# A change to a kernel

A Trainium2 kernel in raw Bass. Each change is traced through the code before it is run; then its result is given, and at the end why.

## The inputs

From the reference program:

~~~python
D_MODEL = 1024
BATCH = 1
SEQ = 2048
DEPTH = 1
GRID_W = 64
CTX_LEN = 256
DN_HEADS = 4
DN_HEAD_DIM = 128
DN_WIDTH = DN_HEADS * DN_HEAD_DIM
DN_CHUNK = 64
DN_CONV_W = 3
HY_WIDTH = 256
HY_BANDS = 16
HY_EMB = 1 + 2 * HY_BANDS
HY_ORDER = 64
HY_CONV_W = 3
HY_TARGET = 1e-2
HY_FAST = 0.3
HY_SLOW = 1.5
SC_WIDTH = 256
SC_CONV_W = 3
N_BRANCH = 3
A_COLS = 4 * DN_WIDTH + 4 * DN_HEADS
B_OFF = A_COLS
C_OFF = B_OFF + 3 * HY_WIDTH
G_OFF = C_OFF + 3 * SC_WIDTH
N_IN = G_OFF + N_BRANCH * D_MODEL
N_EXPERTS = 16
CAPACITY_FACTOR = 2
EXPERT_FF = 768
NORM_EPS = 1e-6
kernel_name = "hybrid_deltanet_hyena_shortconv_ecmoe_diffusion"
~~~

The reference program's inputs, by name, type and shape:

~~~text
x: float32 [1, 2048, 1024]
c: float32 [1, 1024]
ctx: float32 [1, 256, 1024]
c_ctx: float32 [1024]
ada_w: float32 [1, 1024, 6144]
ada_b: float32 [1, 6144]
norm1_g: float32 [1, 1024]
norm2_g: float32 [1, 1024]
w_in: float32 [1, 1024, 6672]
dn_conv_w: float32 [1, 3, 1536]
dn_a_log: float32 [1, 2, 4]
dn_dt_bias: float32 [1, 2, 4]
dn_norm_g: float32 [1, 128]
hy_conv_w: float32 [1, 3, 768]
hy_conv_b: float32 [1, 768]
hy_w1: float32 [1, 33, 64]
hy_b1: float32 [1, 64]
hy_w2: float32 [1, 64, 64]
hy_b2: float32 [1, 64]
hy_w3: float32 [1, 64, 512]
hy_freq: float32 [1, 64]
hy_d_bias: float32 [1, 256]
sc_conv_w: float32 [1, 3, 256]
w_branch_a: float32 [1, 512, 1024]
w_branch_b: float32 [1, 256, 1024]
w_branch_c: float32 [1, 256, 1024]
w_out: float32 [1, 1024, 1024]
router_w: float32 [1, 1024, 16]
exp_w_gate: float32 [1, 16, 1024, 768]
exp_w_up: float32 [1, 16, 1024, 768]
exp_w_down: float32 [1, 16, 768, 1024]
final_norm_g: float32 [1024]
~~~

## The kernel

This version passes the check below. Parts that the changes do not touch are left out, as marked.

~~~python
import math
from contextlib import ExitStack
import numpy as np
import concourse.bass as bass
from concourse import mybir
F32 = mybir.dt.float32
U32 = mybir.dt.uint32
ALU = mybir.AluOpType
ACT = mybir.ActivationFunctionType
AXX = mybir.AxisListType.X
ds = bass.ds
P = 128
D = 1024
KD = D // P
SEQ, CTX = 2048, 256
# ... lines 16 to 19 left out
HEADS, HD = 4, 128
DNW = HEADS * HD
A_COLS = 4 * DNW + 4 * HEADS
# ... lines 23 to 26 left out
NCH = 20
STEPS = (CTX + SEQ) // P
# ... lines 29 to 34 left out
NE, CAP, FF = 16, 256, 768
# ... lines 36 to 74 left out
    none, last = np.zeros((FN, FK)), np.where(n2 % 2 == 0, 1.0, -1.0)
# ... lines 76 to 93 left out
    earlier = lambda half: ((p[:, None, None] % NE == e) & (p[:, None, None] // NE + 8 * half < t)).reshape(P, 17 * NE)
# ... lines 95 to 99 left out
    return {"t_tri": f(tri), "t_lv": f(lv), "t_zero": f(np.zeros((P, BLK // 2))), "t_eye": f(np.eye(P)), "t_fa": f(fa), "t_g": f(gm),
            "t_fd": f(fd), "t_feat": f(feats), "t_win": f(win2), "t_rt": f(rt)}
def build(nc, A, out, stop=99):
    scr = lambda name, shape: nc.dram_tensor(name, shape, F32).ap()
# ... lines 104 to 109 stand in the diff
    fa_d = scr("fa_d", (2, FK, 2, FN, HW))
    fb_d = scr("fb_d", (FK, 2, FN, HW))
    mg_d = scr("mg_d", (KD, P, SEQ))
    cr_d = scr("cr_d", (4, NCH * 4, P))
    mod_d = scr("mod_d", (1, 4 * D))
    x1_d, h2_d = scr("x1_d", (SEQ, D)), scr("h2_d", (SEQ, D + NE))
    with ExitStack() as top:
# ... lines 117 to 124 left out
        def sbt(stack, name, shape, dt=F32):
            return stack.enter_context(nc.sbuf_tensor(name, shape, dt))
# ... lines 127 to 137 left out
        aff = sbt(top, "aff", [P, SEQ // P, NE])
# ... lines 139 to 145 left out
        dst = top.enter_context(ExitStack())
        raw_d0 = dst.enter_context(nc.sbuf_tensor("raw_d0", [P, KD, 2 * P], F32, side="right"))
        raw_in0, img_ok = sem("raw_in0_d"), sem("img_ok")
        with ExitStack() as st:
# ... lines 150 to 159 left out
            ada_in, ada_mm, mrow_ok, m_tr, gain_ok = [sem(f"ada_in{b}") for b in range(4)], sem("ada_mm"), sem("mrow_ok"), sem("m_tr"), sem("gain_ok")
            v_chain, cols_ok, sil_e, sil_ok = sem("v_chain_m"), sem("cols_ok"), sem("sil_e"), sem("sil_ok")
            w_zero, mw_in, f_in, win_in, f_st = sem("w_zero"), sem("mw_in"), [sem("f_in0"), sem("f_in1")], [sem("win_in0"), sem("win_in1")], [sem("f_st0"), sem("f_st1")]
            l_mm, l_arg, l_sin, l3_mm, l3_ok, f_ch = sem("l_mm"), sem("l_arg"), sem("l_sin"), sem("l3_mm"), sem("l3_ok"), sem("f_ch")
            x_in, ss_ok, e_ok, rstd_ok, xn_dve, xn_act = [sem(f"x_in{g}") for g in range(len(groups))], sem("ss_ok"), sem("e_ok_b"), sem("rstd_ok"), sem("xn_dve"), sem("xn_act")
# ... lines 165 to 168 left out
            squares_to = lambda g: sum(t for t, _, _ in groups[:g + 1])
# ... lines 170 to 173 left out
            with nc.Block() as block:
                @block.sync
                def _(sp):
# ... lines 177 to 179 left out
                    sp.dma_start(cb[:, :, :], A["ctx"][0].rearrange("(j p) c -> p j c", p=P)).then_inc(x_in[0], 16)
                    for g in range(1, 5):
                        sp.wait_ge(ada_mm, g)
                        sp.dma_start(rows_of(g), A["x"][0, (g - 1) * TW:g * TW, :].rearrange("(j p) c -> p j c", p=P)).then_inc(x_in[g], 16)
                    sp.dma_start(raw_d0[:, :, :], A["w_in"][0, :, 0:2 * P].rearrange("(k p) c -> p k c", p=P)).then_inc(raw_in0, 16)
                @block.gpsimd
                def _(pool):
# ... lines 187 to 192 left out
                    def load_feat(p):
                        for v in range(2):
                            c = 2 * p + v
                            pool.dma_start(feat[33 * v:33 * v + 33, p, :], A["t_feat"][:, c * TW:(c + 1) * TW]).then_inc(f_in[p], 16)
# ... lines 197 to 216 left out
                def _(act):
# ... lines 218 to 238 left out
                    def squares(g):
                        act.wait_ge(x_in[g], 16)
# ... lines 241 to 250 left out
                    def scaled(g):
                        tiles = groups[g][0]
                        act.wait_ge(rstd_ok, g + 1)
                        for j in range(tiles // 2, tiles):
                            last = act.activation(rows_of(g)[:, j, :], rows_of(g)[:, j, :], ACT.Copy, scale=ss[:, g, j:j + 1])
# ... lines 256 to 290 left out
                def _(dve):
# ... lines 292 to 324 left out
                    def mod_row(b):
                        dve.wait_ge(ada_mm, b + 1)
                        if b >= 2:
                            dve.wait_ge(m_tr, b - 1)
# ... lines 329 to 339 left out
                    dve.wait_ge(m_tr, 4)
# ... lines 341 to 373 left out
                def _(pe):
# ... lines 375 to 378 left out
                    def layer1(p):
                        pe.wait_ge(f_in[p], 32)
# ... lines 381 to 397 left out
                    def mod_turn(b):
# ... lines 399 to 401 left out
                        last.then_inc(m_tr, 1)
# ... lines 403 to 436 left out
        beta = sbt(gst, "beta", [P, NCH, 8])
# ... lines 438 to 467 left out
        with ExitStack() as st:
# ... lines 469 to 527 left out
            with ExitStack():
                @block.sync
                def _(sp):
# ... lines 531 to 534 left out
                    def store(g):
# ... lines 536 to 542 left out
                        if kind != 2:
                            dst = (qT_d, kT_d, None, sz_d)[kind]
# ... lines 545 to 547 left out
                        if kind in (1, 2):
                            r = turn_no[g]
                            dst = (None, kN_d, vN_d)[kind]
# ... lines 551 to 719 left out
                def _(act):
                    act.preload_act_table_set("natural_log_exp_and_others")
                    def kept(dst, bank, mm, used, ok, Q):
# ... lines 723 to 725 left out
                        act.activation(dst[:, :], bank[:, :], ACT.Copy).then_inc(ok, 1)
                    def gate_values():
                        act.wait_ge(gd, 3)
                        act.activation(beta[:, :, :], beta[:, :, :], ACT.Exp, scale=-1.0).then_inc(ga, 1)
# ... lines 730 to 735 left out
                    def gate_exps():
                        act.wait_ge(sums_mm, 1)
                        for i, dst in enumerate((egc, egc, erest, erest, etot, etot)):
                            d = i % 2
                            act.activation(dst[:, :, d * 4:d * 4 + 4], Y[:, i * 80:(i + 1) * 80].rearrange("p (c h) -> p c h", h=4),
                                           ACT.Exp).then_inc(sums_ok, 1)
                        for d in range(2):
                            act.activation(ncum[:, :, d * 4:d * 4 + 4], Y[:, d * 80:(d + 1) * 80].rearrange("p (c h) -> p c h", h=4),
                                           ACT.Copy, scale=-1.0).then_inc(sums_ok, 1)
                    def gate_rows_of_sums():
                        act.wait_ge(sums_mm, 2)
                        act.activation(gT_all[:, 0, :], Y[0:NCH * 4, :], ACT.Copy).then_inc(sums_ok, 1)
                    def context(Q):
# ... lines 749 to 752 left out
                        act.activation(cx[:, :, :].rearrange("p r t -> p (r t)"), Y[:, :], ACT.Copy).then_inc(cx_ok, 1)
                    def centre(g):
# ... lines 755 to 763 left out
                        if kind < 3:
                            col = R_DNW + 12 + kind * 4 + h
                            act.activation(tmp[:, g % TB, 0:w], source(g)[:, 0:w], ACT.Copy, scale=cols[:, col:col + 1]).then_inc(conv1, 1)
                        else:
                            act.activation(tmp[:, g % TB, 0:w], source(g)[:, 0:w], ACT.Copy).then_inc(conv1, 1)
# ... lines 769 to 789 left out
                    def to_nat(g):
# ... lines 791 to 794 left out
                        act.activation(nat[:, r % NTB, 0:w], PS[6 + r % 2][:, 0:w], ACT.Copy).then_inc(nat_ok, 1)
# ... lines 796 to 807 left out
                    def gate_rows(n):
# ... lines 809 to 812 left out
                        act.activation(gT[0:16, n % 2, 0:w], PS[6 + n % 2][0:16, 0:w], ACT.Copy).then_inc(rows_cp, 1)
# ... lines 814 to 854 left out
                def _(dve):
# ... lines 856 to 940 left out
                    over = lambda v: v[:, :].unsqueeze(1).to_broadcast([P, NCH, 8])
                    def gate_inputs():
                        dve.wait_ge(gates_tr, len(gate_groups))
                        link(dve.tensor_copy(gl[:, 0:STEPS, :].rearrange("p c g -> p (c g)"), PS[5][:, 0:STEPS * 16]))
                        link(dve.tensor_copy(gl[:, STEPS:NCH, :], gl[:, 0:2, :]))
                        link(dve.tensor_scalar_max(beta[:, :, :], gl[:, :, 0:8], CLAMP))
                        dve.wait_ge(gw_in, 48)
                        link(dve.tensor_tensor(gx[:, :, :], gl[:, :, 8:16], over(dtb), ALU.add))
                    def gate_values():
                        dve.wait_ge(ga, 1)
                        link(dve.tensor_scalar_add(beta[:, :, :], beta[:, :, :], 1.0))
                        link(dve.reciprocal(beta[:, :, :], beta[:, :, :]))
# ... lines 953 to 1005 left out
        dst.close()
# ... lines 1007 to 1012 left out
        with ExitStack() as st:
            NL = len(LEVELS)
            AHEAD, DEEP = 4, 5
            lv = sbt(st, "lv", [P, NL, P])
            big = lambda name, n: sbt(st, name, [P, n, HEADS, P])
            kF, qF = [raw_h[:, i].rearrange("p k c -> p (k c)").rearrange("p (r d h t) -> p r d h t", r=2, d=2, t=P) for i in range(2)]
            AT6, Nc, N2 = big("AT", 6), big("Nc", AHEAD), sbt(st, "N2", [P, HEADS, P])
            AT4 = hTc[:, :, :].rearrange("p k c -> p (k c)").rearrange("p (n h t) -> p n h t", n=4, t=P)
            at_bufs = [AT4[:, n] for n in range(4)] + [AT6[:, n] for n in range(6)]
            CR, R, S, O, TTF = big("CR", 2), big("R", 2), big("S", 2), sbt(st, "O", [P, 2, 2, HEADS, P]), big("TTF", 2)
            kT, qT, kN, vN, T = [sbt(st, n, [P, 2, 2, HEADS, P]) for n in ("kT", "qT", "kN", "vN", "T")]
            V = big("V", 2)
            E1, Tq, TTm = [sbt(st, n, [P, HEADS, P]) for n in ("E1", "Tq", "TTm")]
            Tb = sbt(st, "Tb", [P, 2, 2, 256])
            negc = sbt(st, "negc", [P, NCH, 8])
            shared = gm[:, :, :].rearrange("p k c -> p (k c)")
# ... lines 1029 to 1034 stand in the diff
            at_ok, n_ok, nc_ok, inv, neg_ok = sem("at_ok"), sem("n_ok"), sem("nc_ok"), sem("inv"), sem("neg_ok")
            P_mm, P_ok, U_mm, up_ok, T_tr, TT_ok = sem("P_mm"), sem("P_ok"), sem("U_mm"), sem("up_ok"), sem("T_tr"), sem("TT_ok")
            Tq_ok, F_tr, fin_ok = sem("Tq_ok"), sem("F_tr"), sem("fin_ok")
            kd_ok, k_mm, q_mm, o1_ok, r_ok = sem("kd_ok"), sem("k_mm"), sem("q_mm"), sem("o1_ok"), sem("r_ok")
            TR_mm, v_ok, upd_mm, out_mm, sx_ok, s_ok, o_ok = sem("TR_mm"), sem("v_ok"), sem("upd_mm"), sem("out_mm"), sem("sx_ok"), sem("s_ok"), sem("o_ok")
            heads = range(HEADS)
            b4 = lambda bank: PS[bank][:, :].rearrange("p (h c) -> p h c", c=P)
            mask4 = lambda m: m.unsqueeze(1).to_broadcast([P, HEADS, P])
            def mixed(v, b, h, n, first):
                at = v[:, first, h, :]
# ... lines 1045 to 1050 stand in the diff
            column = lambda v, s, d, h: v[:, chunk(s, d), d * 4 + h:d * 4 + h + 1]
            attn = lambda s, d: at_bufs[s % DEEP * 2 + d]
            cum_rows = lambda f, d: attn(f, d) if f < 2 else R[:, d] if f == 3 else CR[:, d]
            cum_sem = lambda f: cr_in[f // 2 if f < AHEAD else f % 2]
            cum_loads = lambda f: 64 if f < AHEAD else 64 + 32 * ((f - AHEAD) // 2 + 1)
# ... lines 1056 to 1085 left out
            def front_bank(f, what):
                if f >= AHEAD:
                    return 3
                return ((0, 4, 5, 2, 3), (0, 4, 5, 2, 3), (0, 0, 1, 6, 7), (0, 4, 5, 6, 7))[f][what]
            with ExitStack():
                @block.sync
                def _(sp):
# ... lines 1093 to 1106 stand in the diff
                    def load_sums(f):
                        for d in range(2):
                            if f >= AHEAD:
                                sp.wait_ge(Em_ok, nth(0 if f == AHEAD else f - 1, d))
                            sp.dma_start(cum_rows(f, d), sums_of(f, d).rearrange("h t -> (h t)").unsqueeze(0).to_broadcast([P, HEADS * P])).then_inc(cum_sem(f), 16)
                    def load_keys(s):
                        for d in range(2):
                            if s >= 2:
                                sp.wait_ge(q_mm, nth(s - 2, d))
                            sp.dma_start(kT[:, s % 2, d], chunked(kT_d, s, d)).then_inc(ldk[s % 2], 16)
                            sp.dma_start(qT[:, s % 2, d], chunked(qT_d, s, d)).then_inc(ldk[s % 2], 16)
                    def load_values(s):
                        for d in range(2):
                            if s >= 2:
# ... lines 1121 to 1126 stand in the diff
                    def load_blocks(b):
                        for w in range(2):
                            f = 2 * b + w
                            sp.wait_ge(nc_st[w], 16 * (b + 1))
# ... lines 1131 to 1149 left out
                    def store_output(s):
                        for d in range(2):
                            sp.wait_ge(o_ok, nth(s, d))
                            sp.dma_start(chunked(o_d[d], s, d), O[:, s % 2, d]).then_inc(o_st[s % 2], 16)
# ... lines 1154 to 1180 left out
                    load_blocks(1)
                    load_sums(4)
                    load_front(4)
# ... lines 1184 to 1189 stand in the diff
                        if s % 2 and s + 2 < STEPS:
                            load_inverse(s + 2)
                        if s + AHEAD + 1 < STEPS:
                            load_sums(s + AHEAD + 1)
# ... lines 1194 to 1199 stand in the diff
                            store_blocks((s + 2) // 2)
                            load_inverse(s + 2)
# ... lines 1202 to 1208 stand in the diff
                    sp.wait_ge(raw_h_in, 32)
                    sp.wait_ge(g_in, 16)
                    for r in range(2):
                        sp.wait_ge(o_st[r], 32 * (STEPS // 2))
                @block.tensor
                def _(pe):
                    def mm4(bank, lhsT, rhs):
                        for h in heads:
                            last = pe.matmul(b4(bank)[:, h, :], lhsT[:, h, :], rhs[:, h, :], start=True, stop=True)
                        return last
                    def key_product(f, d):
                        pe.wait_ge(ldf[f % 2], 64 * (f // 2 + 1))
                        if f == 0:
                            pe.wait_ge(rn1, len(normed_units))
                        elif f == 2:
                            pe.wait_ge(conv1, NG)
                            pe.wait_ge(conv3, len(conv_units))
                        elif f < AHEAD:
# ... lines 1227 to 1234 stand in the diff
                            pe.wait_ge((c11_ok, c12_ok)[d], NQ)
                        elif f == 2:
                            pe.wait_ge(nat_ok, len(turned_units))
                        elif f < AHEAD:
# ... lines 1239 to 1246 stand in the diff
                        if l == 0:
                            pe.wait_ge(t_in[m % 2], 16 * (m // 2 + 1))
                            pe.wait_ge(nc_ok, m + 1)
# ... lines 1250 to 1253 left out
                        for h in heads:
                            last = pe.matmul(b4(0)[:, h, :], Nc[:, m % AHEAD, h, :], mixed(v, b, h, 1, 0), start=True, stop=True)
                        last.then_inc(P_mm, 1)
                        pe.wait_ge(Tq_ok, level(m, l))
                        for h in heads:
                            last = pe.transpose(b4(1)[:, h, :], Tq[:, h, :], eye[:, :])
# ... lines 1260 to 1264 left out
                    def inverse_turned(m):
                        pe.wait_ge(up_ok, level(m, NL - 1))
                        for d in range(2):
                            for h in heads:
                                last = pe.transpose(b4(d)[:, h, :], T[:, m % 2, d, h, :], eye[:, :])
                        last.then_inc(F_tr, 1)
                    def key_state(s, d):
                        if s >= 1:
                            pe.wait_ge(o_ok, nth(s - 1, d))
                        pe.wait_ge(s_ok, nth(s, d))
# ... lines 1275 to 1278 left out
                    def corrected(s, d):
                        pe.wait_ge(r_ok, nth(s, d))
                        pe.wait_ge(fin_ok, 2 * s + 2)
                        mm4(4 + 2 * d, TTF[:, d], R[:, d]).then_inc(TR_mm, 1)
                    def state_update(s, d):
                        pe.wait_ge(v_ok, nth(s, d))
                        pe.wait_ge(kd_ok, nth(s, d))
                        pe.wait_ge(o1_ok, nth(s, d))
                        mm4(5 + 2 * d, kN[:, s % 2, d], V[:, d]).then_inc(upd_mm, 1)
                    def output(s, d):
                        mm4(4 + 2 * d, attn(s, d), V[:, d]).then_inc(out_mm, 1)
# ... lines 1290 to 1296 left out
                    for f in range(2, AHEAD):
# ... lines 1298 to 1301 left out
                    pe.wait_ge(nc_ok, AHEAD - 1)
                    merge_inner(0, 0)
                    merge_outer(0, 0)
                    pe.wait_ge(at_ok, nth(AHEAD - 1, 1))
# ... lines 1306 to 1313 left out
                    for s in range(STEPS):
                        f, m = s + AHEAD, s + 1
                        ahead, merging = f < STEPS, m < STEPS
# ... lines 1317 to 1321 left out
                            query_state(s, 0)
                            query_state(s, 1)
                        corrected(s, 0)
# ... lines 1325 to 1349 stand in the diff
                @block.scalar
                def _(act):
                    def decay(f, d):
                        act.wait_ge(cm_ok, nth(f, d))
                        if f >= DEEP:
                            act.wait_ge(out_mm, nth(f - DEEP, d))
# ... lines 1356 to 1361 stand in the diff
                            last = act.activation(V[:, d, h, :], b4(4 + 2 * d)[:, h, :], ACT.Copy, scale=column(beta, s, d, h))
                        last.then_inc(v_ok, 1)
                    def other_halves(m, l):
# ... lines 1365 to 1369 left out
                        act.activation(Tq[:, :, :].rearrange("p h (n t b) -> p (h n) t b", t=2, b=b), mixed(T[:, m % 2], b, 0, HEADS, 1), ACT.Copy).then_inc(Tq_ok, 1)
                    def turned(m, l):
                        act.wait_ge(T_tr, level(m, l))
                        act.activation(TTm[:, :, :].rearrange("p h c -> p (h c)"), PS[1][:, :], ACT.Copy).then_inc(TT_ok, 1)
                    def finished(m):
                        act.wait_ge(F_tr, m + 1)
                        for d in range(2):
                            act.activation(TTF[:, d].rearrange("p h c -> p (h c)"), PS[d][:, :], ACT.Copy).then_inc(fin_ok, 1)
                    def scaled(s, d):
                        act.wait_ge(q_mm, nth(s, d))
                        if s >= 2:
                            act.wait_ge(o_st[s % 2], 32 * (s // 2))
                        for h in heads:
                            last = act.activation(O[:, s % 2, d, h, :], b4(5 + 2 * d)[:, h, :], ACT.Copy, scale=column(egc, s, d, h))
# ... lines 1384 to 1388 left out
                    for f in range(2, AHEAD):
                        for d in range(2):
                            decay(f, d)
                    for l in range(NL):
                        other_halves(0, l)
# ... lines 1394 to 1399 stand in the diff
                        if m < STEPS:
                            other_halves(m, 0)
                        finished(s)
                        scaled(s, 0)
                        scaled(s, 1)
                        weighted(s, 0)
                        weighted(s, 1)
# ... lines 1407 to 1414 stand in the diff
                        pool.wait_ge(cum_sem(f), cum_loads(f))
                        if f == 2 and d == 0:
                            pool.wait_ge(neg_ok, 1)
# ... lines 1418 to 1422 left out
                    def decayed_state(s, d):
                        pool.wait_ge(q_mm, nth(s, d))
                        pool.tensor_tensor(S[:, d], S[:, d], per_token(etot, s, d), ALU.mult).then_inc(sx_ok, 1)
                    pool.wait_ge(cm_ok, 4)
                    for f in range(2, AHEAD):
# ... lines 1428 to 1431 left out
                    for d in range(2):
                        masked(AHEAD, d)
                    solve(pool, 1, 0)
                    for s in range(STEPS):
                        f = s + AHEAD
                        for d in range(2):
                            decayed_state(s, d)
                        if s % 2 == 0 and s + 2 < STEPS:
                            solve(pool, (s + 2) // 2, 1)
                        if f + 1 < STEPS:
                            for d in range(2):
                                masked(f + 1, d)
                        if s + 1 < STEPS:
                            decayed_keys(s + 1)
                        if s % 2 and f < STEPS:
                            solve(pool, (s + 3) // 2, 0)
                @block.vector
                def _(dve):
                    def masked(f, d):
                        dve.wait_ge(cum_sem(f), cum_loads(f))
# ... lines 1452 to 1471 stand in the diff
                        if s == 0 and d == 0:
                            dve.wait_ge(neg_ok, 2)
                        for h in heads:
                            last = dve.scalar_tensor_tensor(R[:, d, h, :], b4(4 + 2 * d)[:, h, :], column(negc, s, d, h), vN[:, s % 2, d, h, :], ALU.mult, ALU.add)
                        last.then_inc(r_ok, 1)
                    def state_added(s, d):
                        dve.wait_ge(upd_mm, nth(s, d))
                        dve.wait_ge(sx_ok, nth(s, d))
                        dve.tensor_tensor(S[:, d], S[:, d], b4(5 + 2 * d), ALU.add).then_inc(s_ok, 1)
                    def output_added(s, d):
                        dve.wait_ge(out_mm, nth(s, d))
                        dve.wait_ge(o1_ok, nth(s, d))
                        dve.tensor_tensor(O[:, s % 2, d], O[:, s % 2, d], b4(4 + 2 * d), ALU.add).then_inc(o_ok, 1)
                    def crossed(m, l):
                        dve.wait_ge(P_mm, level(m, l))
                        dve.tensor_tensor(E1[:, :, :], b4(0), mask4(lv[:, l, :]), ALU.mult).then_inc(P_ok, 1)
                    def joined(m, l):
                        b = LEVELS[l]
                        dve.wait_ge(U_mm, level(m, l))
                        t = mixed(T[:, m % 2], b, 0, HEADS, 0)
# ... lines 1492 to 1517 left out
                    front(AHEAD - 1)
# ... lines 1519 to 1521 left out
                    for s in range(STEPS):
                        f, m = s + AHEAD, s + 1
                        ahead, merging = f < STEPS, m < STEPS
# ... lines 1525 to 1528 left out
                        if ahead:
# ... lines 1530 to 1534 left out
                        if ahead:
# ... lines 1536 to 1538 left out
                        if ahead:
# ... lines 1540 to 1543 left out
                        if ahead:
# ... lines 1545 to 1548 left out
                        if ahead:
# ... lines 1550 to 1561 left out
        with ExitStack() as st:
# ... lines 1563 to 1586 left out
            convs = lambda q, i: sum(4 for v in quads[:q] if v[1] in conv_kinds) + i + 1
# ... lines 1588 to 1619 left out
            with nc.Block() as block:
# ... lines 1621 to 1715 left out
                def _(act):
                    def kept(dst, bank, mm, used, ok, q):
# ... lines 1718 to 1720 left out
                        act.activation(dst[:, :], bank[:, :], ACT.Copy).then_inc(ok, 1)
                    def scale_tiles(tiles):
                        for t in tiles:
                            act.wait_ge(md_in[t % RM], 16 * (t // RM + 1))
                            act.activation(md[t % RM], md[t % RM], ACT.Copy, scale=csil[:, 0, t % KD:t % KD + 1]).then_inc(sc_ok, 1)
                    def middle(q, i):
# ... lines 1727 to 1730 left out
                        if kind == 5:
# ... lines 1732 to 1734 left out
                            act.activation(tm2[:, i % 2, :], tmp[:, i % 2, :], ACT.Copy, scale=cols[:, R_SCW + 2 + h:R_SCW + 3 + h]).then_inc(mid_ok, 1)
# ... lines 1736 to 1739 left out
                        dst = (at(x0T, q, i), at(zT, q, i), tmp[:, i % 2, :])[kind]
                        act.activation(dst, summand(q, i), ACT.Identity, bias=cols[:, R_HYB + kind * 2 + h:R_HYB + kind * 2 + h + 1],
                                       scale=cols[:, R_HYW + 6 + kind * 2 + h:R_HYW + 6 + kind * 2 + h + 1]).then_inc(mid_ok, 1)
                    def to_nat(q, i):
# ... lines 1744 to 1749 left out
                        act.activation(nat[:, i % 2, :], PS[4 + i % 2][:, :], ACT.Copy).then_inc(znat_ok, 1)
# ... lines 1751 to 2000 left out
        TILES = SEQ // P
# ... lines 2002 to 2006 left out
        with ExitStack() as st:
# ... lines 2008 to 2019 left out
            with nc.Block() as block:
# ... lines 2021 to 2078 left out
                def _(act):
                    act.preload_act_table_set("natural_log_exp_and_others")
                    def store(m):
# ... lines 2082 to 2085 left out
                        act.activation(bk[:, v, :], PS[6 + v][:, :], ACT.Copy).then_inc(c_cp, 1)
# ... lines 2087 to 2102 left out
                    for m in range(PARTS):
# ... lines 2104 to 2106 left out
                        act.activation(xs[:, m % 2, :], PS[m % 2][:, :], ACT.Copy).then_inc(sx_cp, 1)
# ... lines 2108 to 2117 left out
                def _(dve):
# ... lines 2119 to 2122 left out
                    def scaled(t):
                        if 0 <= t < TILES:
                            dve.wait_ge(ort, t + 1)
                            dve.tensor_tensor(own(t), own(t), ss[:, t, :].unsqueeze(2).to_broadcast([P, HEADS, P]), ALU.mult).then_inc(on_ok, 1)
# ... lines 2127 to 2149 left out
        with ExitStack() as st:
# ... lines 2151 to 2162 left out
            with nc.Block() as block:
# ... lines 2164 to 2242 left out
                def _(act):
                    act.dma_start(fd[:, 0:NB, :], A["t_fd"][:, 0:NB, :]).then_inc(fd0_in, 16)
                    for b in range(NBLK):
                        if b >= 2:
                            act.wait_ge(y_tr[b % 2], b // 2)
                        for e in range(BE * b, BE * (b + 1)):
                            act.wait_ge(d_mm, e + 1)
                            act.activation(ys[:, b % 2, e % BE * 2:e % BE * 2 + 2, :], PS[e % 4][0:FN, :].rearrange("p (s c) -> p s c", s=2), ACT.Copy).then_inc(d_ev, 1)
# ... lines 2251 to 2253 left out
        with ExitStack() as st:
# ... lines 2255 to 2289 left out
            with nc.Block() as block:
# ... lines 2291 to 2384 left out
                def _(act):
                    def kept(dst, bank, mm, ok, q):
                        act.wait_ge(mm, q + 1)
                        act.activation(dst[:, :], bank[:, :], ACT.Copy).then_inc(ok, 1)
# ... lines 2389 to 2409 left out
                def _(dve):
                    def gated(q, i):
                        dve.wait_ge(o_mm, 4 * q + i + 1)
                        dve.wait_ge(sg_ok[i], q + 1)
                        if quads[q][2] == 0:
                            if q >= 3:
                                dve.wait_ge(mg_st[i], 16 * (q // 3))
                            dst = mg[:, i, :]
                        else:
                            dst = sg[:, i, :]
                        dve.tensor_tensor(dst, sg[:, i, :], O(q, i)[:, :], ALU.mult).then_inc(pr_ok[i], 1)
# ... lines 2421 to 2531 left out
        with ExitStack() as st:
# ... lines 2533 to 2554 left out
            with nc.Block() as block:
# ... lines 2556 to 2657 left out
                def _(dve):
# ... lines 2659 to 2690 left out
                    def softmax(t):
# ... lines 2692 to 2699 left out
                        dve.tensor_scalar(aff[:, t, :], aff[:, t, :], sm[:, q, :], None, ALU.mult).then_inc(aff_ok, 1)
# ... lines 2701 to 2733 left out
                def _(act):
                    act.preload_act_table_set("natural_log_exp_and_others")
                    def kept(dst, bank, mm, used, ok, m):
# ... lines 2737 to 2739 left out
                        act.activation(dst[:, :], bank[:, :], ACT.Copy).then_inc(ok, 1)
                    def exponent(t):
                        q = t % 2
                        act.wait_ge(mx_ch, t * 2 + 2)
                        act.activation(aff[:, t, :], PS[6][:, 0:NE], ACT.Exp, bias=mx[:, q, :], accum_out=sm[:, q, :]).then_inc(ex_ok, 1)
                    def to_sbuf(t):
# ... lines 2746 to 2749 left out
                        act.activation(h2T[:, t % 2, 4:8, :].rearrange("p k t -> p (k t)"), PS[5][:, :], ACT.Copy).then_inc(h2_cp, 1)
# ... lines 2751 to 2805 left out
        with ExitStack() as st:
# ... lines 2807 to 2838 left out
            n_in, n_sq, n_ln, n_rt, n_ok, n_st, d_mm = [sem(f"tok_in{t}") for t in range(TILES)], sem("n_sq"), sem("n_ln"), sem("n_rt"), sem("n_ok_x"), sem("n_st"), sem("d_mm_x")
# ... lines 2840 to 2870 left out
            with nc.Block() as block:
                @block.sync
                def _(sp):
                    sp.dma_start(h2_d[:, D:D + NE].rearrange("(t p) e -> p t e", p=P), aff[:, :, :]).then_inc(aff_st, 16)
# ... lines 2875 to 2884 left out
                    def store_tokens(t):
                        sp.wait_ge(n_ok, t + 1)
# ... lines 2887 to 2905 left out
                def _(dve):
# ... lines 2907 to 2928 left out
                    def slots():
# ... lines 2930 to 2938 left out
                        for g, op in enumerate((ALU.is_gt, ALU.is_equal)):
                            dve.tensor_tensor(mask[:, g], aff[:, :, :], limit, op).then_inc(mask_ok, 1)
# ... lines 2941 to 3034 left out
                    def summed(n, dst, bank, mm, other, other_ok, ok):
                        dve.wait_ge(mm, n + 1)
                        dve.wait_ge(other_ok, n + 1)
                        if n % 3 == 2:
                            dve.tensor_tensor(dst, bank[:, :], other[:, :], ALU.add).then_inc(ok, 1)
                        else:
                            dve.tensor_tensor(dst, cols3(bank), cols3(other), ALU.add).then_inc(ok, 1)
# ... lines 3042 to 3065 left out
                    def normed(*tiles):
                        for t in tiles:
                            dve.wait_ge(n_rt, t + 1)
                            dve.scalar_tensor_tensor(tokens(t), tokens(t), sf[:, t, :], fgb[:, :], ALU.mult, ALU.mult).then_inc(n_ok, 1)
# ... lines 3070 to 3111 left out
                    def down(e):
                        n = 3 * e + 2
                        part = lambda j, c: ye[:, j, c * 512:(c + 1) * 512]
# ... lines 3115 to 3132 left out
                    def last_down():
                        part = lambda j, c: ye[:, j, c * 512:(c + 1) * 512]
                        def onto_rows(i):
# ... lines 3136 to 3139 left out
                            dve.tensor_tensor(part(j, c), part(j, c), xe[:, 1 - LAST % 2, j, c * 512:(c + 1) * 512], ALU.add).then_inc(rows_ok, 1)
# ... lines 3141 to 3164 left out
                def _(act):
                    def to_sbuf(e):
                        if e >= 1:
                            act.wait_ge(c21_mm, 3 * e - 1)
                        for k2 in range(KD // 2):
                            act.wait_ge(xe_tr, e * 4 + k2 + 1)
                            act.activation(xeT[:, 2 * k2:2 * k2 + 2, :].rearrange("p k t -> p (k t)"), PS[k2][:, :], ACT.Copy).then_inc(xe_cp, 1)
                    def kept(n, dst, bank, mm, used, ok):
# ... lines 3173 to 3175 left out
                        if n % 3 == 2:
                            act.activation(dst[:, :], bank[:, :], ACT.Copy).then_inc(ok, 1)
                        else:
                            act.activation(dst[:, 0:HF * P], bank[:, 0:HF * P], ACT.Copy).then_inc(ok, 1)
# ... lines 3180 to 3479 left out
~~~

## The check

Each version is built for the chip and then run in the instruction-level simulator with its race detector on. The run must end, and the outputs must be finite and agree with the reference within bounds. A version can fail by a data race, a semaphore race, a deadlock, NaN or inf, wrong values, a read of memory that it has not written, or a refusal by the build. The simulator fills memory that was never written with NaN and refuses most reads of bytes that still belong to an earlier tile.

## Change 1, to the kernel above

~~~diff
--- before.py
+++ after.py
@@ -104,6 +104,7 @@
     sz_d = scr("sz_d", (16, P, HEADS, P))
     kT_d, qT_d, kN_d, vN_d = [scr(n, (NCH, P, HEADS, P)) for n in ("kT_d", "qT_d", "kN_d", "vN_d")]
     o_d = [scr(n, (NCH, P, HEADS, P)) for n in ("of_d", "ob_d")]
+    kk_d, kq_d = [scr(n, (NCH, P, HEADS, P)) for n in ("kk_d", "kq_d")]
     nc_d, ti_d = scr("nc_d", (STEPS, 32 * BLK)), scr("ti_d", (4, 64 * BLK))
     z_d = scr("z_d", (SEQ, HW))
     h_d = scr("h_d", (SEQ, 2 * HW))
@@ -1029,6 +1030,11 @@
             nb = [shared[:, r * 256:(r + 1) * 256] for r in range(2)]
             raw_u = [shared[64:128, 512 + r * 256:512 + (r + 1) * 256] for r in range(2)]
             prod, unit = sbt(st, "prod", [P, 64]), shared[:, 1024:1280]
+            KEPT, AGAIN = range(AHEAD, NCH // 2 - 1), range(NCH // 2 + 1, NCH - AHEAD)
+            keysA, keysB = sbt(st, "keysA", [P, HEADS, P]), sbt(st, "keysB", [P, 2, P])
+            kk_parts = [[(keysA[:, 0:2], 0), (keysA[:, 2:4], 2)], [(aff.rearrange("p a b -> p (a b)").rearrange("p (h t) -> p h t", t=P), 0), (keysB[:, :, :], 2)]]
+            kept_ok, KEPT0 = m_tr, 4
+            kk_st, kq_st, ST0 = f_in[0], f_in[1], 32
             ldf, ldk, ldv, o_st = [[sem(f"{name}{r}") for r in range(2)] for name in ("ldf", "ldk", "ldv", "o_st")]
             lv_in, nc_st, nb_in, tb_st, t_in = sem("lv_in"), [sem("nc_st0"), sem("nc_st1")], [sem("nb_in0"), sem("nb_in1")], [sem("tb_st0"), sem("tb_st1")], [sem("t_in0"), sem("t_in1")]
             cr_in, cm_ok, Em_ok, kk_mm, kq_mm = [sem("cr_in0"), sem("cr_in1")], sem("cm_ok"), sem("Em_ok"), sem("kk_mm"), sem("kq_mm")
@@ -1045,6 +1051,10 @@
                 step = (1 - 2 * first) * HEADS * P + b
                 return bass.AP(at.tensor, at.offset, [list(at.ap[0]), [2 * b, n * P // (2 * b)], [step, 2], [1, b]])
             nth = lambda s, d: 2 * s + d + 1
+            formed = lambda f, d: 2 * sum(1 for v in range(f) if v not in AGAIN) + d + 1
+            copied = lambda f, i: KEPT0 + 4 * (f - AHEAD) + i
+            kk_stored = lambda f: ST0 + 64 * (f - AHEAD + 1)
+            kq_stored = lambda f: ST0 + 32 * (f - AHEAD + 1)
             level = lambda m, l: NL * m + l + 1
             chunk = lambda s, d: s if d == 0 else NCH - 1 - s
             per_token = lambda v, s, d: v[:, chunk(s, d), d * 4:d * 4 + 4].unsqueeze(2).to_broadcast([P, HEADS, P])
@@ -1093,14 +1103,21 @@
                     chunked = lambda src, s, d: src[chunk(s, d)]
                     padded = lambda v: v.rearrange("(q r) -> q r", r=BLK)[:, 0:ROWS * P].rearrange("q (i c) -> q i c", c=P)
                     def load_front(f):
-                        if f >= 2:
-                            sp.wait_ge(kq_mm, nth(f - 2, 1))
+                        if f >= 2 and f - 2 in AGAIN:
+                            sp.wait_ge(at_ok, nth(f - 2, 1))
+                        elif f >= 2:
+                            sp.wait_ge(kq_mm, formed(f - 2, 1))
+                        if f - 2 in KEPT:
+                            sp.wait_ge(kq_st, kq_stored(f - 2))
+                        if f in AGAIN:
+                            sp.wait_ge(kk_st, kk_stored(NCH - 1 - f))
+                            sp.wait_ge(kq_st, kq_stored(NCH - 1 - f))
                         for d in range(2):
-                            sp.dma_start(kF[:, f % 2, d], chunked(kT_d, f, d)).then_inc(ldf[f % 2], 16)
+                            sp.dma_start(kF[:, f % 2, d], chunked(kk_d if f in AGAIN else kT_d, f, d)).then_inc(ldf[f % 2], 16)
                         if f == 1:
                             sp.wait_ge(c21_mm, NQ)
                         for d in range(2):
-                            sp.dma_start(qF[:, f % 2, d], chunked(qT_d, f, d)).then_inc(ldf[f % 2], 16)
+                            sp.dma_start(qF[:, f % 2, d], chunked(kq_d if f in AGAIN else qT_d, f, d)).then_inc(ldf[f % 2], 16)
                     def sums_of(f, d):
                         half, c = divmod(chunk(f, d), NCH // 2)
                         return cr_d[2 * d + half, c * 8 + d * 4:c * 8 + d * 4 + 4]
@@ -1121,6 +1138,15 @@
                                 sp.wait_ge(upd_mm, nth(s - 2, d))
                             sp.dma_start(kN[:, s % 2, d], chunked(kN_d, s, d)).then_inc(ldv[s % 2], 16)
                             sp.dma_start(vN[:, s % 2, d], chunked(vN_d, s, d)).then_inc(ldv[s % 2], 16)
+                    def store_key_products(f):
+                        for d in range(2):
+                            sp.wait_ge(kept_ok, copied(f, d + 1))
+                            for part, h in kk_parts[d]:
+                                sp.dma_start(chunked(kk_d, f, d)[:, h:h + 2], part).then_inc(kk_st, 16)
+                    def store_query_products(f):
+                        for d in range(2):
+                            sp.wait_ge(kept_ok, copied(f, d + 3))
+                            sp.dma_start(chunked(kq_d, f, d), qF[:, f % 2, d]).then_inc(kq_st, 16)
                     def store_gram(f):
                         sp.wait_ge(nc_ok, f + 1)
                         sp.dma_start(nc_d[f].rearrange("(h r) -> h r", r=8 * BLK)[:, 0:P * P].rearrange("h (s c) -> s h c", c=P), Nc[:, f % AHEAD]).then_inc(nc_st[f % 2], 16)
@@ -1184,6 +1210,8 @@
                     for s in range(STEPS):
                         if s >= 1:
                             store_output(s - 1)
+                        if s + AHEAD - 1 in KEPT:
+                            store_query_products(s + AHEAD - 1)
                         if s + 1 < STEPS:
                             load_keys(s + 1)
                             load_values(s + 1)
@@ -1194,6 +1222,8 @@
                             load_front(s + AHEAD + 1)
                         if s + AHEAD < STEPS:
                             store_gram(s + AHEAD)
+                        if s + AHEAD in KEPT:
+                            store_key_products(s + AHEAD)
                         if s % 2 and s + AHEAD < STEPS:
                             load_blocks((s + 3) // 2)
                         if s % 2 == 0 and s + 2 < STEPS:
@@ -1202,7 +1232,7 @@
                         if s == STEPS - AHEAD:
                             for q in range(2):
                                 c0 = B_OFF + q * HW
-                                sp.wait_ge(kq_mm, nth(STEPS - 1, 1))
+                                sp.wait_ge(kq_mm, formed(STEPS - 1, 1))
                                 sp.dma_start(raw_h[:, q], A["w_in"][0, :, c0:c0 + HW].rearrange("(k p) c -> p k c", p=P)).then_inc(raw_h_in, 16)
                             sp.dma_start(gm[:, :, :], A["t_g"]).then_inc(g_in, 16)
                     store_output(STEPS - 1)
@@ -1227,8 +1257,12 @@
                             pe.wait_ge(n_ok, nth(f // 2, d))
                         elif d == 0:
                             pe.wait_ge(at_ok, nth(f - 1, 1))
+                            if f - 1 in KEPT:
+                                pe.wait_ge(kept_ok, copied(f - 1, 4))
                         else:
                             pe.wait_ge(n_ok, nth(f, 0))
+                            if f in KEPT:
+                                pe.wait_ge(kept_ok, copied(f, 1))
                         mm4(front_bank(f, 1 + d), kF[:, f % 2, d], kF[:, f % 2, d]).then_inc(kk_mm, 1)
                     def query_product(f, d):
                         if f == 0:
@@ -1239,8 +1273,12 @@
                             pe.wait_ge(at_ok, nth(f - 1, d))
                         elif d == 0:
                             pe.wait_ge(n_ok, nth(f, 1))
+                            if f in KEPT:
+                                pe.wait_ge(kept_ok, copied(f, 2))
                         else:
                             pe.wait_ge(at_ok, nth(f, 0))
+                            if f in KEPT:
+                                pe.wait_ge(kept_ok, copied(f, 3))
                         mm4(front_bank(f, 3 + d), kF[:, f % 2, d], qF[:, f % 2, d]).then_inc(kq_mm, 1)
                     def merge_inner(m, l):
                         v, b = T[:, m % 2], LEVELS[l]
@@ -1325,25 +1363,25 @@
                         corrected(s, 1)
                         if merging:
                             merge_inner(m, 0)
-                        if ahead:
+                        if ahead and f not in AGAIN:
                             key_product(f, 0)
                         state_update(s, 0)
                         if merging:
                             merge_outer(m, 0)
                         state_update(s, 1)
-                        if ahead:
+                        if ahead and f not in AGAIN:
                             key_product(f, 1)
                         if merging:
                             merge_inner(m, 1)
                         output(s, 0)
                         if merging:
                             merge_outer(m, 1)
-                        if ahead:
+                        if ahead and f not in AGAIN:
                             query_product(f, 0)
                         output(s, 1)
                         if merging:
                             merge_inner(m, 2)
-                        if ahead:
+                        if ahead and f not in AGAIN:
                             query_product(f, 1)
                         if merging:
                             merge_outer(m, 2)
@@ -1356,6 +1394,16 @@
                         for h in heads:
                             last = act.activation(attn(f, d)[:, h, :], cum_rows(f, d)[:, h, :], ACT.Exp, bias=column(ncum, f, d, h))
                         last.then_inc(Em_ok, 1)
+                    def key_copied(f, d):
+                        act.wait_ge(kk_mm, formed(f, d))
+                        if d == 0 and f > AHEAD:
+                            act.wait_ge(kk_st, kk_stored(f - 1))
+                        for part, h in kk_parts[d]:
+                            last = act.activation(part, b4(3)[:, h:h + 2], ACT.Copy)
+                        last.then_inc(kept_ok, 1)
+                    def query_copied(f, d):
+                        act.wait_ge(kq_mm, formed(f, d))
+                        act.activation(qF[:, f % 2, d], b4(3), ACT.Copy).then_inc(kept_ok, 1)
                     def weighted(s, d):
                         act.wait_ge(TR_mm, nth(s, d))
                         for h in heads:
@@ -1394,6 +1442,8 @@
                         turned(0, l)
                     for s in range(STEPS):
                         f, m = s + AHEAD, s + 1
+                        if f - 1 in KEPT:
+                            query_copied(f - 1, 1)
                         if f < STEPS:
                             for d in range(2):
                                 decay(f, d)
@@ -1407,8 +1457,12 @@
                         if m < STEPS:
                             turned(m, 0)
                             for l in range(1, NL):
+                                if f in KEPT:
+                                    key_copied(f, l - 1)
                                 other_halves(m, l)
                                 turned(m, l)
+                            if f in KEPT:
+                                query_copied(f, 0)
                 @block.gpsimd
                 def _(pool):
                     def masked(f, d):
@@ -1452,20 +1506,24 @@
                         dve.wait_ge(neg_ok, 1)
                         dve.tensor_tensor(cum_rows(f, d), cum_rows(f, d), mask4(off[:, d, :]), ALU.add).then_inc(cm_ok, 1)
                     def gram(f, d):
-                        dve.wait_ge(kk_mm, nth(f, d))
+                        if f in AGAIN:
+                            dve.wait_ge(ldf[f % 2], 64 * (f // 2 + 1))
+                        else:
+                            dve.wait_ge(kk_mm, formed(f, d))
                         dve.wait_ge(Em_ok, nth(f, d))
                         if d and f >= 1:
                             dve.wait_ge(nc_ok, f)
                         dst = N2[:, :, :] if d else Nc[:, f % AHEAD]
                         for h in heads:
-                            last = dve.scalar_tensor_tensor(dst[:, h, :], attn(f, d)[:, h, :], column(beta, f, d, h), b4(front_bank(f, 1 + d))[:, h, :], ALU.mult, ALU.mult)
+                            last = dve.scalar_tensor_tensor(dst[:, h, :], attn(f, d)[:, h, :], column(beta, f, d, h), (kF[:, f % 2, d] if f in AGAIN else b4(front_bank(f, 1 + d)))[:, h, :], ALU.mult, ALU.mult)
                         last.then_inc(n_ok, 1)
                     def gram_sum(f):
                         dve.wait_ge(n_ok, nth(f, 1))
                         dve.tensor_tensor(Nc[:, f % AHEAD], Nc[:, f % AHEAD], N2[:, :, :], ALU.add).then_inc(nc_ok, 1)
                     def attention(f, d):
-                        dve.wait_ge(kq_mm, nth(f, d))
-                        dve.tensor_tensor(attn(f, d), attn(f, d), b4(front_bank(f, 3 + d)), ALU.mult).then_inc(at_ok, 1)
+                        if f not in AGAIN:
+                            dve.wait_ge(kq_mm, formed(f, d))
+                        dve.tensor_tensor(attn(f, d), attn(f, d), qF[:, f % 2, d] if f in AGAIN else b4(front_bank(f, 3 + d)), ALU.mult).then_inc(at_ok, 1)
                     def rest(s, d):
                         dve.wait_ge(k_mm, nth(s, d))
                         dve.wait_ge(ldv[s % 2], 64 * (s // 2 + 1))
~~~

### Trace

1. The hunks, in order.
 - New DRAM scratch `kk_d`, `kq_d`, each (20, P, 4, P).
 - `KEPT`, `AGAIN`, `keysA` (2 KiB/partition), `keysB` (1 KiB), a view of `aff` (256 floats). `kept_ok` aliases `m_tr` with base 4; `kk_st`, `kq_st` alias `f_in[0]`, `f_in[1]` with base 32.
 - Counters `formed`, `copied`, `kk_stored`, `kq_stored`.
 - `load_front`: new waits, and the source is switched for `AGAIN`.
 - New SP stores and their two call sites; the `raw_h` wait now uses `formed`.
 - PE: extra `kept_ok` waits before the bank 3 products; products skipped for `AGAIN`.
 - ACT: `key_copied`, `query_copied` and their call sites.
 - DVE: `gram` and `attention` read kF/qF for `AGAIN`.

2. Ranges. STEPS = 18, NCH = 20, so KEPT = 4..8 and AGAIN = 11..15. `chunk(8,0)=8`, `chunk(8,1)=11`; `chunk(11,0)=11`, `chunk(11,1)=8`. Each AGAIN step f reads the two chunks stored by step 19-f with directions swapped. The products are k·k and k·q of one chunk; masks enter through attn, so direction does not alter them. Values match.

3. Counters. `kk_mm` gets 22 increments for f = 0..10; f = 16 makes 23 and 24, and `formed(16,0)` = 2·11+1 = 23. `formed(17,1)` = 26, the total. `copied(f,i)` = 4+4(f-4)+i, and ACT increments in the order key 0, key 1, query 0, then query 1 at the start of the next trip. PE calls levels 0, 1, 2, so NL = 3, and `key_copied(f, l - 1)` gives d = 0, 1. Total for f = 8 is 24 = `copied(8,4)`.

4. Are the bases right? `dve.wait_ge(m_tr, 4)` fits four `mod_turn` increments; the calls are left out. `load_feat` adds 32 per p, and `pe.wait_ge(f_in[p], 32)` agrees. These belong to an earlier block. Any later use in left-out lines cannot be checked.

5. Store buffers. `key_copied(5,0)` waits `kk_stored(4)` = 32+64 = 96, all four stores of f = 4 (keysA twice, aff, keysB). The d = 1 copy follows on ACT, so the one wait covers both. Stores for f = 5 start only after that wait, so increments of two steps do not mix. `kq_st` for f is met in `load_front(f+2)` on the trip that stored f, before f+1 is stored. `aff` is rewritten by `softmax` much later, and `load_front(11)` waits `kk_stored(8)` = 352, so its DMA reads are over.

6. Slots of kF/qF. f = 10 replaces 8: `kq_mm` formed(8,1), then `kq_st`. f = 11 replaces 9: `kq_mm` suffices, since no copy was made. f = 13 replaces 11, which DVE reads: `at_ok nth(11,1)` = 24, and DVE is strict FIFO, so the gram reads precede. f = 17 replaces 15 the same way. At s = 14 `raw_h` is overwritten after `kq_mm` 26; SP already passed `at_ok` for 15 in `load_front(17)`. DVE's `ldf` wait of 64·(f//2+1) covers all four loads.

7. DRAM ordering. `load_front(11)` runs at s = 6 and waits 352 and 32+160 = 192; the f = 8 stores were issued at s = 4 and s = 5. f = 15 waits only for f = 4's totals, already exceeded.

8. Bank 3 between PE and ACT. `query_product(f,0)` waits `copied(f,2)`, `query_product(f,1)` waits `copied(f,3)`, `key_product(f,1)` waits `copied(f,1)`, and `key_product(f+1,0)` waits `copied(f,4)`. Every overwrite by PE follows ACT's read.

9. Could ACT and PE block each other? `query_product(f,1)` needs `query_copied(f,0)`, behind `turned(m,2)`, which needs `T_tr`. The transposes stand in `merge_inner(m,2)`, issued before that query product; the increment line is left out, but the transposes are there. `key_product(f,1)` needs `key_copied(f,0)`, behind `turned(m,0)` from `merge_inner(m,0)`, also earlier. `query_product(f,0)` needs `key_copied(f,1)`, behind `turned(m,1)` from `merge_inner(m,1)`, also earlier. `query_copied(f-1,1)` at trip start needs only PE's previous trip. SP's `store_query_products` needs the same. `key_copied(f,0)` waits for stores issued on SP's previous trip. No cycle appears.

10. What did the skipped `kk_mm` wait protect? `gram(f,0)` writes `Nc[:, f % 4]`, last read by PE for m = f-4. `crossed` waits `P_mm`, attached after those Nc matmuls; its level 2 call for that m must come on the previous DVE trip, as PE's merges require. The Nc store is over too: blocks load after `nc_st`, and `t_in` precedes the merge.

11. What did skipped PE products protect? `output(s,d)` carries no `at_ok` wait. PE's last such wait before trip 12 is `at_ok nth(10,0)`, so are `output(10,1)` and `output(11,*)` open? SP waits `at_ok` 24 in `load_front(13)` at s = 8, then issues `load_keys(10)` at s = 9, and PE must await `ldk` to use those keys (line left out). PE also waits `r_ok` of trips 10 and 11, incremented by much later DVE instructions in a FIFO. Trip 12's `key_product(16,0)` waits `nth(15,1)` before `output(12,*)`. This closes.

12. DVE's own order for AGAIN: `attention` overwrites attn after gram read it. `gram_sum` waits `n_ok nth(f,1)` on DVE; its place before `attention` is in left-out lines, and the engine is in order in any case.

13. ACT and DVE both read bank 3 after the same `kk_mm` or `kq_mm`, and nothing orders the two reads. The Trainium skill's PSUM page counts read against read on one bank and quadrant as a collision on the chip. Neither access writes, so a detector of conflicting memory accesses has nothing to report unless it also models bank reads. This remains a real open risk.

14. Operands. ACT copies PSUM to fp32 SBUF, shapes [P,2,P] and [P,4,P] matching. DVE takes two SBUF inputs both starting at partition 0. DMAs touch only SBUF and DRAM. `aff` has 256 elements = 2·128. Growth is 3 KiB; the total cannot be formed.

15. Weighing: all counts, slot reuses and DRAM reads close. The riskiest new access is the `AGAIN` read of kF/qF refilled from scratch, closed by `sp.wait_ge(kk_st, kk_stored(NCH - 1 - f))`, its `kq_st` twin, and DVE's `ldf` wait. The remaining danger is the unordered double read of bank 3, then unseen reuse of the borrowed semaphores. The forecast is a pass.

Verdict before the run: it passes the check (chance of passing: 73 in 100).

### Result

The version failed with a data race.

~~~text
PsumBankConflict: PSUM bank conflict (core 0): DVE READ(bank3) and the earlier Activation READ(bank3) both use PSUM bank 3, partitions 0-31, and nothing orders them: the earlier instruction is Activation instruction #682 and engine DVE is only synchronized with Activation instructions through #663.
Prior Instruction I-7900 : ACT Activation out=[dt.float32@keysA_set+256:[[512, 128], [1, 256]]] in=[dt.float32@bank3_set+256:[[512, 128], [1, 256]], 0, 1, 0] func=ActivationFunctionType.Copy  update:S[m_tr]++1
Current Instruction I-9686 : DVE TensorScalarPtr wait:S[Em_ok]>=9 out=[dt.float32@Nc_set:[[2048, 128], [1, 128]]] in=[dt.float32@AT_set+2048:[[3072, 128], [1, 128]], dt.float32@beta_set+32:[[160, 128], [1, 1]], dt.float32@bank3_set:[[512, 128], [1, 128]]] op0=AluOpType.mult reverse0=False op1=AluOpType.mult reverse1=False apply_transpose=False is_tensor_scalar_addr=False is_scalar_tensor_tensor=True is_tensor_tensor_scan=False negate_second_output=False 
~~~

## Trying a fix

Step 13 found this fault. The message's Activation read, #682 updating `m_tr`, is `key_copied`; the DVE read of bank3 into `Nc` is `gram(4, 0)`, its `Em_ok` 9 being `nth(4, 0)`. Both copy functions need DVE's `n_ok` or `at_ok` first, counts PE already awaits.

~~~diff
--- before.py
+++ after.py
@@ -1397,4 +1397,5 @@
                     def key_copied(f, d):
                         act.wait_ge(kk_mm, formed(f, d))
+                        act.wait_ge(n_ok, nth(f, d))
                         if d == 0 and f > AHEAD:
                             act.wait_ge(kk_st, kk_stored(f - 1))
@@ -1404,4 +1405,5 @@
                     def query_copied(f, d):
                         act.wait_ge(kq_mm, formed(f, d))
+                        act.wait_ge(at_ok, nth(f, d))
                         act.activation(qF[:, f % 2, d], b4(3), ACT.Copy).then_inc(kept_ok, 1)
                     def weighted(s, d):
~~~

Each ACT copy now follows the DVE read of the same product, and PE refills bank 3 only after `kept_ok`. PE already waits for the same `n_ok` and `at_ok` counts before its next bank 3 product, so a cycle through ACT's later merge copies is unlikely. DVE's left-out order keeps some deadlock risk, and the first stop may hide trouble with `aff`, the borrowed semaphores or the `AGAIN` steps. A pass is favoured. Chance of passing: 77 in 100.

The patched version stopped with an error in the simulator.

~~~text
RuntimeError: Attempt to update semaphore #120 f_in0 but it's being used by a software dma
~~~

### A second try, on top of the first

The run shows that the bank 3 conflict is gone and that another fault, hidden by it, now appears. The simulator refuses an update of semaphore #120, `f_in0`. `load_feat` raises `f_in[p]` by DMAs of `pool`, which are software DMAs, and `kk_st = f_in[0]` lets SP's stores in `store_key_products` raise the same semaphore; `kq_st = f_in[1]` repeats the slip. The line `kk_st, kq_st, ST0` set it off. A repair has to lend semaphores that only SP's DMAs have raised. `x_in[0]` and `x_in[1]` fit: each printed load on them is issued by `sp` and adds 16, and `squares` waits for 16, so the base becomes 16. Borrowing them needs no further semaphore. It is likely that no left-out line rebinds or raises them.

~~~diff
--- before.py
+++ after.py
@@ -1035,5 +1035,5 @@
             kk_parts = [[(keysA[:, 0:2], 0), (keysA[:, 2:4], 2)], [(aff.rearrange("p a b -> p (a b)").rearrange("p (h t) -> p h t", t=P), 0), (keysB[:, :, :], 2)]]
             kept_ok, KEPT0 = m_tr, 4
-            kk_st, kq_st, ST0 = f_in[0], f_in[1], 32
+            kk_st, kq_st, ST0 = x_in[0], x_in[1], 16
             ldf, ldk, ldv, o_st = [[sem(f"{name}{r}") for r in range(2)] for name in ("ldf", "ldk", "ldv", "o_st")]
             lv_in, nc_st, nb_in, tb_st, t_in = sem("lv_in"), [sem("nc_st0"), sem("nc_st1")], [sem("nb_in0"), sem("nb_in1")], [sem("tb_st0"), sem("tb_st1")], [sem("t_in0"), sem("t_in1")]
~~~

Both store semaphores are now raised by SP's DMAs alone, and every threshold in `kk_stored` and `kq_stored` moves with `ST0`, so the counts keep their distances from the base of 16. The risks are a left-out rebinding or further use of `x_in`, and a fault in the store or `AGAIN` steps, which the earlier stop kept from running. The printed loads and the wait for 16 make a pass the likelier end. Chance of passing: 77 in 100.

The patched version passed the check.

The run confirms that both refusals are gone: each ACT copy follows DVE's read, and one kind of DMA raises each store semaphore. This cures both faults. It gives up the overlap of the two bank 3 reads. The left-out DVE lines leave open whether the other order, with DVE waiting on `kept_ok`, would deadlock. The second try says that a repair "has to lend semaphores that only SP's DMAs have raised". That is too strict: the message bars only a semaphore that a software DMA is using. That no left-out line disturbs `x_in` was a guess, which the pass supports. The `n_ok` and `at_ok` waits were not tested apart, nor was the version run on a chip.

## Why change 1 failed

Two engines on one PSUM bank and quadrant need an order between them, read against read included; the Trainium skill's PSUM page gives this rule. `gram` and `key_copied` both start from `kk_mm`, which releases them together. Before the change only DVE read these products, so its wait on PE, with PE's wait on `n_ok` or `at_ok` before the next product, was enough.

The second fault has its own rule, given by the second message: a semaphore in use by a software DMA takes no update from another kind of source. Before the change the printed increments of `f_in` all came from DMAs of `pool`.

A chip would be harmed by the first fault if the reads overlap: that page measured status 1004 and wrong data for ScalarE and VectorE reads. This kernel on a chip: not run. What a chip does with the second is not shown.

The trace in hindsight. Step 13 found the pair and cited the right rule, then weakened it: "Neither access writes, so a detector of conflicting memory accesses has nothing to report unless it also models bank reads." The run shows that the detector models them. The printed waits of `key_copied` and `gram` put neither read behind the other, so the finding should have decided the forecast. Step 15 named it the remaining danger, yet called the `AGAIN` read the riskiest access and forecast a pass.

Step 8 tested bank 3 only between PE and ACT. The same gap stood between `query_copied` and `attention`, which the first message does not name; the patch orders that pair too.

Step 4 checked the bases of the borrowed semaphores by count and asked about later use. It did not ask who raises them. `load_feat` shows `pool.dma_start` on `f_in`, while the new stores are `sp.dma_start`, so the mixing of the two kinds could be read from printed lines, though the rule that refuses it came with the message. The patched version borrows `x_in` with base 16. The totals 96, 352 and 192 of steps 5 and 7, right for base 32, become 80, 336 and 176 there.

Step 12 closed with "the engine is in order in any case". That is too loose: the skill's VectorE page says program order does not make a same-engine read after write safe. `attention` behind `gram` on attn is a write after read, and the calls that would show their order are left out.

To carry over. When a change adds a second engine that uses a PSUM bank and quadrant, look for an order, direct or through other engines, between the two users as well as between each of them and the next matmul. A semaphore that both wait on releases them together and orders nothing between them. When a change borrows a semaphore, check what raised it before, a software DMA above all, as well as its count.
